# A change to a kernel

A Trainium2 kernel in Tile for eight cores. Each change is traced through the code before it is run; then its result is given, and at the end why.

## The inputs

From the reference program:

~~~python
D_MODEL = 1024
BATCH = 1
SEQ = 512
DEPTH = 1
NSA_HEADS = 8
NSA_KV_GROUPS = 2
NSA_HEAD_DIM = 64
NSA_WIDTH = NSA_HEADS * NSA_HEAD_DIM
NSA_KV_WIDTH = NSA_KV_GROUPS * NSA_HEAD_DIM
CMP_LEN = 32
CMP_STRIDE = 16
CMP_HIDDEN = 256
SEL_BLOCK = 64
SEL_TOPN = 16
WINDOW = 512
Q_BLOCK = 128
ROPE_THETA = 500000.0
ROPE_DIM = NSA_HEAD_DIM // 4
RET_HEADS = 4
RET_QK_DIM = 128
RET_V_DIM = 256
RET_QK_WIDTH = RET_HEADS * RET_QK_DIM
RET_V_WIDTH = RET_HEADS * RET_V_DIM
RET_CHUNK = 128
RET_ROPE_BASE = 10000.0
RMS_EPS = 1e-6
GN_EPS = 1e-6
PROJ_SIZES = (
    NSA_WIDTH,
    NSA_KV_WIDTH,
    NSA_KV_WIDTH,
    NSA_KV_WIDTH,
    NSA_KV_WIDTH,
    NSA_KV_WIDTH,
    NSA_KV_WIDTH,
    NSA_HEADS * 3,
    NSA_WIDTH,
    RET_QK_WIDTH,
    RET_QK_WIDTH,
    RET_V_WIDTH,
    RET_V_WIDTH,
    D_MODEL,
    D_MODEL,
)
PROJ_TOTAL = sum(PROJ_SIZES)
kernel_name = "hybrid_nsa_retention_gated_block"
_drawn_inputs = setup_float32
def setup_float32(seed: int = 0) -> dict:
    key = jax.random.key(0)
    ks = jax.random.split(key, 16)
    f32 = jnp.float32
    nrm = lambda k, shape, fan_in: jax.random.normal(k, shape, f32) * (fan_in ** -0.5)
    cmp_in = CMP_LEN * NSA_HEAD_DIM
    return {
        "x": jax.random.normal(ks[0], (BATCH, SEQ, D_MODEL), f32),
        "norm_pre": 1.0 + 0.05 * jax.random.normal(ks[1], (D_MODEL,), f32),
        "w_in": nrm(ks[2], (D_MODEL, PROJ_TOTAL), D_MODEL),
        "b_nsa_gate": 0.1 * jax.random.normal(ks[3], (NSA_HEADS * 3,), f32),
        "cmp_pe_k": 0.02 * jax.random.normal(ks[4], (CMP_LEN, NSA_HEAD_DIM), f32),
        "cmp_w1_k": nrm(ks[5], (cmp_in, CMP_HIDDEN), cmp_in),
        "cmp_w2_k": nrm(ks[6], (CMP_HIDDEN, NSA_HEAD_DIM), CMP_HIDDEN),
        "cmp_pe_v": 0.02 * jax.random.normal(ks[7], (CMP_LEN, NSA_HEAD_DIM), f32),
        "cmp_w1_v": nrm(ks[8], (cmp_in, CMP_HIDDEN), cmp_in),
        "cmp_w2_v": nrm(ks[9], (CMP_HIDDEN, NSA_HEAD_DIM), CMP_HIDDEN),
        "w_nsa_o": nrm(ks[10], (NSA_WIDTH, D_MODEL), NSA_WIDTH),
        "w_ret_o": nrm(ks[11], (RET_V_WIDTH, D_MODEL), RET_V_WIDTH),
        "w_out": nrm(ks[12], (D_MODEL, D_MODEL), D_MODEL),
        "norm_post": 1.0 + 0.05 * jax.random.normal(ks[13], (D_MODEL,), f32),
    }
def setup_float32(seed=0):
    import zlib
    import numpy as np
    out = dict(_drawn_inputs(seed))
    spreads = {}
    factors = {'b_nsa_gate': 8.0, 'cmp_pe_k': 64.0, 'cmp_pe_v': 8.0}
    for name, (base, spread) in spreads.items():
        noise = np.random.default_rng([zlib.crc32(name.encode()), seed]).standard_normal(out[name].shape)
        drawn = base * np.exp(spread * noise) if base else spread * noise
        out[name] = __import__('jax').numpy.asarray(drawn.astype(out[name].dtype))
    for name, factor in factors.items():
        out[name] = (out[name] * factor).astype(out[name].dtype)
    return out
def setup_inputs():
    return {k: jnp.asarray(v).astype(jnp.bfloat16) for k, v in setup_float32(0).items()}
~~~

## The kernel

This version passes the check below. Lines that stand in the diff are not repeated here, as marked.

~~~python
import math
import numpy as np
# ... lines 3 to 8 stand in the diff
AF = mybir.ActivationFunctionType
AX = mybir.AxisListType
NEG = -1.0e30
def input_shard_spec():
    return {}
def _consts():
    p = np.arange(128)
    ident = np.eye(128)
    cm = np.where(p[None, :] <= p[:, None], 0.0, NEG)
    c = np.arange(32)
    cmpm = np.zeros((128, 4, 32))
    valid = np.zeros((128, 4))
    for b in range(4):
        t = b * 128 + p
        cmpm[:, b, :] = np.where((c[None, :] * 16 + 31 <= t[:, None]) & (c[None, :] < 31), 0.0, NEG)
        valid[:, b] = (t >= 31)
    cA = np.concatenate([ident, cm, cmpm.reshape(128, 128)], axis=1).astype(ml_dtypes.bfloat16)
    pos = np.arange(512, dtype=np.float64)
    rinv = 1.0 / (10000.0 ** np.linspace(0.0, 1.0, 64))
    ra = pos[:, None] * rinv[None, :]
    cosr = np.cos(ra).reshape(4, 128, 64).transpose(1, 0, 2)
    sinr = np.sin(ra).reshape(4, 128, 64).transpose(1, 0, 2)
    ropeR = np.concatenate([cosr, -sinr, sinr], axis=2).astype(ml_dtypes.bfloat16)
    ninv = 1.0 / (500000.0 ** (np.arange(0, 16, 2) / 16.0))
    na = pos[:, None] * ninv[None, :]
    cosn = np.cos(na).reshape(4, 128, 8).transpose(1, 0, 2)
    sinn = np.sin(na).reshape(4, 128, 8).transpose(1, 0, 2)
    cc = np.concatenate([cosn, cosn], axis=2)
    ss = np.concatenate([-sinn, sinn], axis=2)
    ropeN = np.zeros((2, 128, 4, 2, 3, 16))
    for v in range(2):
        for s in range(3):
            if s == 1 and v == 1:
                ropeN[v, :, :, 0, s, :] = 1.0
            else:
                ropeN[v, :, :, 0, s, :] = cc
                ropeN[v, :, :, 1, s, :] = ss
    logg = np.log(1.0 - 2.0 ** (-5.0 - np.arange(4)))
    f = np.arange(512)
    dec = np.zeros((4, 128, 512))
    d = f[None, :] - p[:, None]
    for h in range(4):
# ... lines 51 to 57 stand in the diff
    cA_d, rR_d, rN_d, dec_d, cF_d = _consts()
    cA_t = nc.inline_tensor(cA_d, name="cA_tab")
    rR_t = nc.inline_tensor(rR_d, name="rR_tab")
    rN_t = nc.inline_tensor(rN_d, name="rN_tab")
    dec_t = nc.inline_tensor(dec_d, name="dec_tab")
    cF_t = nc.inline_tensor(cF_d, name="cF_tab")
    sp = nc.sync
    pid = sp.partition_id()
    pidv = nc.vector.partition_id()
    x, w = ins["x"], ins["w_in"]
    wt = w.rearrange("(k p) c -> p k c", p=128)
    with tc.sbuf_pool(name="sb", bufs=1) as sb, \
         tc.sbuf_pool(name="wk", bufs=2) as wk, \
         tc.psum_pool(name="pst", bufs=2) as pst, \
# ... lines 72 to 87 stand in the diff
        g = pid // 4
# ... lines 89 to 113 stand in the diff
                         in_=ins[nm].rearrange("(l d) c -> d l c", d=64)[:, :, bass.ds(i4 * 64, 64)])
# ... lines 115 to 140 stand in the diff
        em = sb.tile([128, 8, 2, 64], BF, name="em")
        eob = sb.tile([128, 8, 64], BF, name="eob")
        eoa = sb.tile([64, 8, 64], BF, name="eoa")
        eo = sb.tile([128, 8, 512], BF, name="eo")
        gps = pst.tile([128, 1024], BF, name="gps", tag="tp")
        nc.tensor.transpose(gps[:, 0:8], gp8[:], ident[0:8, 0:8])
        gp = sb.tile([128, 8], F32, name="gp")
        nc.vector.tensor_copy(gp[:], gps[:, 0:8])
        hT = sb.tile([128, 8, 512], BF, name="hT")
        for b in range(4):
            ssq = wk.tile([128, 1], F32, name="ssq")
            junk = wk.tile([128, 1024], BF, name="junk")
            nc.scalar.activation(junk[:], xb[b][:], AF.Square, accum_out=ssq[:])
            ms = wk.tile([128, 1], F32, name="ms")
            nc.vector.tensor_scalar(ms[:], ssq[:], 1.0 / 1024, 1e-6, ALU.mult, ALU.add)
            r = wk.tile([128, 1], F32, name="r")
            nc.gpsimd.tensor_tensor(r[:], ms[:], mh[:, 0:1], ALU.pow)
            xn = wk.tile([128, 1024], BF, name="xn")
            nc.vector.tensor_scalar(xn[:], xb[b][:], r[:], None, ALU.mult)
            tp = pst.tile([128, 8, 128], BF, name="tp", tag="tp")
# ... lines 161 to 183 stand in the diff
                t2 = wk.tile([128, 3, 16], F32, name="t2")
                nc.vector.tensor_tensor(t1[:], n3[:, :, 0:16], rN[:, b, 0], ALU.mult)
# ... lines 186 to 234 stand in the diff
                    nc.tensor.matmul(ph[s_, 0:31], w1[s_, l, :], kcb[s_, l, :], start=(l == 0), stop=(l == 31), skip_group_check=True)
            hx = sb.tile([128, 31], F32, name="hx")
            nc.vector.tensor_copy(hx[:], ph[:, 0:31])
            h2 = sb.tile([128, 31], F32, name="h2")
            nc.vector.tensor_tensor(h2[:], hx[:], hx[:], ALU.mult)
            c0 = math.sqrt(2.0 / math.pi)
            nc.vector.tensor_scalar(h2[:], h2[:], 0.044715 * c0, c0, ALU.mult, ALU.add)
            nc.vector.tensor_tensor(h2[:], h2[:], hx[:], ALU.mult)
            ht = sb.tile([128, 31], F32, name="ht")
            nc.scalar.activation(ht[:], h2[:], AF.Tanh)
            nc.vector.tensor_scalar(hx[:], hx[:], 0.5, None, ALU.mult)
            hid = sb.tile([128, 32], BF, name="hid")
# ... lines 247 to 252 stand in the diff
                    nc.tensor.matmul(pb[:, 0:323], hT[:, k, b * 128:(b + 1) * 128], wB[:, k, :], start=(k == 0), stop=(k == 7))
                th = wk.tile([128, 192], F32, name="th")
                nc.scalar.activation(th[:], pb[:, 0:192], AF.Tanh, scale=0.5)
                nc.vector.scalar_tensor_tensor(zs[:, b, :], th[:], 1.0, pb[:, 0:192], ALU.add, ALU.mult)
                nc.scalar.copy(vr[:, b, :], pb[:, 192:320])
                nc.vector.tensor_tensor(gl[:, b, :], pb[:, 320:323], bg[:], ALU.add)
# ... lines 259 to 267 stand in the diff
                ps_ = pss.tile([128, 512], F32, name="ps_", tag="s")
                nc.tensor.matmul(ps_[:, 0:n], krT[:, jb * 128:(jb + 1) * 128], qrT[:, jb * 128:512], start=True, stop=True)
                p_ = sb.tile([128, 512], BF, name=f"prt{jb}")
                nc.vector.tensor_tensor(p_[:, 0:n], ps_[:, 0:n], dec[:, 0:n], ALU.mult)
                pt.append(p_)
            po = pso.tile([128, 4, 128], F32, name="po", tag="o")
            bst = sb.tile([128, 4, 6], F32, name="bst")
            mv = sb.tile([128, 4, 2], F32, name="mv")
            for ib in range(4):
                for jb in range(ib + 1):
                    nc.tensor.matmul(po[:, ib, :], pt[jb][:, (ib - jb) * 128:(ib - jb + 1) * 128], vr[:, jb, :],
                                     start=(jb == 0), stop=(jb == ib), skip_group_check=True)
                nc.vector.bn_stats(bst[:, ib, :], po[:, ib, :])
# ... lines 281 to 294 stand in the diff
            mean = sb.tile([128, 4], F32, name="mean")
            dm = sb.tile([128, 4], F32, name="dm")
            va = sb.tile([128, 4], F32, name="va")
            nc.vector.tensor_tensor(mean[:], s2[:, 0, :, 0], s2[:, 1, :, 0], ALU.add)
            nc.vector.tensor_scalar(mean[:], mean[:], 0.5, None, ALU.mult)
            nc.vector.tensor_tensor(dm[:], s2[:, 0, :, 0], s2[:, 1, :, 0], ALU.subtract)
            nc.vector.scalar_tensor_tensor(dm[:], dm[:], 0.25, dm[:], ALU.mult, ALU.mult)
            nc.vector.tensor_tensor(va[:], s2[:, 0, :, 1], s2[:, 1, :, 1], ALU.add)
            nc.vector.tensor_scalar(va[:], va[:], 0.5, 1e-6, ALU.mult, ALU.add)
# ... lines 304 to 389 stand in the diff
                    nc.tensor.matmul(yb[:, c, :], wro[:, R, c * 128:(c + 1) * 128], eob[:, R, :], start=(R == 0), stop=(R == 7), skip_group_check=True)
            mb = sb.tile([128, 8, 64], F32, name="mb")
            nc.vector.scalar_tensor_tensor(mb[:], em[:, :, 1, :], 1.0, yb[:], ALU.add, ALU.mult)
            ya = psp.tile([128, 8, 64], F32, name="ya", tag="pj")
            for c in range(8):
                for R in range(8):
                    nc.tensor.matmul(ya[:, c, :], wno[:, R, c * 128:(c + 1) * 128], eoa[:, R, :], start=(R == 0), stop=(R == 7), skip_group_check=True)
            ma = sb.tile([128, 8, 64], F32, name="ma")
            nc.vector.scalar_tensor_tensor(ma[:], em[:, :, 0, :], 1.0, ya[:], ALU.add, ALU.mult)
            mT = sb.tile([128, 8, 64], BF, name="mT")
            nc.vector.tensor_tensor(mT[:], ma[:], mb[:], ALU.add)
            pf = pss.tile([128, 512], F32, name="pf", tag="s")
            for c in range(8):
                for hf in range(2):
                    nc.tensor.matmul(pf[64 * hf:64 * hf + 64, :], mT[:, c, :], wou[:, c, hf * 512:(hf + 1) * 512],
                                     start=(c == 0), stop=(c == 7), skip_group_check=True)
            fss = sb.tile([128, 1], F32, name="fss")
            fj = sb.tile([128, 512], F32, name="fj")
            nc.scalar.activation(fj[:], pf[:], AF.Square, accum_out=fss[:])
            ft = sb.tile([128, 512], F32, name="ft")
            nc.vector.tensor_tensor(ft[:], pf[:], gpo[:], ALU.mult)
            pq = pso.tile([128, 1], F32, name="pq", tag="o")
            nc.tensor.matmul(pq[:], pairm, fss[:], start=True, stop=True)
            fm = sb.tile([128, 1], F32, name="fm")
            nc.vector.tensor_scalar(fm[:], pq[:], 1.0 / 1024, 16e-6, ALU.mult, ALU.add)
            fr = sb.tile([128, 1], F32, name="fr")
# ... lines 416 to 422 stand in the diff
~~~

## The check

Each version is built for the chip and then run in the instruction-level simulator with its race detector on. The run must end, and the outputs must be finite and agree with the reference within bounds. A version can fail by a data race, a semaphore race, a deadlock, NaN or inf, wrong values, a read of memory that it has not written, or a refusal by the build. The simulator fills memory that was never written with NaN and refuses most reads of bytes that still belong to an earlier tile. Tile gives a tile its slot at its first write; tiles of one tag take their slots in the order in which the code first writes them, while other ready work may be reordered; a deadlock over slots is found when the kernel is built. The race detector takes semaphore waits and drains, with what follows from them, as order. Queue order serves between TensorE's matmuls and transposes, except in the row-tile case below; on another engine it does not order a compute instruction's write after an earlier compute instruction's read, whatever the distance. It also counts as data races, when nothing orders them, two engines on one PSUM bank and 32-partition quadrant, reads included; two matmuls from different row tiles of one tiling mode into one bank and quadrant; and two Pool instructions in which different Q7 cores both read or both write the same 16 partitions, the cores being counted from each operand's start partition. A wait on an engine's compute instruction covers its earlier compute instructions. Most reads of SBUF or PSUM bytes last written under another tensor's name are refused, padding included.

## Change 1, to the kernel above

~~~diff
--- before.py
+++ after.py
@@ -3,6 +3,7 @@
 import ml_dtypes
 from concourse import mybir
 import concourse.bass as bass
+from concourse.libnrt import PhysicalAddress, get_dma_mask_from_physical, logical_to_physical_core_id
 BF = mybir.dt.bfloat16
 F32 = mybir.dt.float32
 ALU = mybir.AluOpType
@@ -51,7 +52,7 @@
         dec[h] = np.where(d >= 0, np.exp(np.maximum(d, 0) * logg[h]), 0.0) * (128.0 ** -0.5)
     pair = (p[:, None] % 64 == p[None, :] % 64).astype(np.float32)
     cF = np.concatenate([pair, valid], axis=1).astype(np.float32)
-    return (cA, ropeR.reshape(128, 4 * 192), ropeN.astype(np.float32).reshape(2, 128, 384),
+    return (cA, ropeR.reshape(128, 4 * 192), ropeN.astype(ml_dtypes.bfloat16).reshape(2, 128, 384),
             dec.astype(ml_dtypes.bfloat16), cF)
 def kernel(tc, ins, outs):
     nc = tc.nc
@@ -72,16 +73,12 @@
          tc.psum_pool(name="psp", bufs=2) as psp, \
          tc.psum_pool(name="pss", bufs=2) as pss, \
          tc.psum_pool(name="pso", bufs=2) as pso:
-        xb = []
-        for b in range(4):
-            t = sb.tile([128, 1024], BF, name=f"x{b}")
-            (sp if b % 2 == 0 else nc.scalar).dma_start(out=t[:], in_=x[0, b * 128:(b + 1) * 128, :])
-            xb.append(t)
+        gp8 = sb.tile([8, 128], BF, name="gp8")
         cA = sb.tile([128, 384], BF, name="cA")
-        nc.scalar.dma_start(out=cA[:], in_=cA_t[:, :])
         ident, cmask = cA[:, 0:128], cA[:, 128:256]
-        gp8 = sb.tile([8, 128], BF, name="gp8")
-        nc.scalar.dma_start(out=gp8[:], in_=ins["norm_pre"].rearrange("(k p) -> k p", p=128))
+        xb = [sb.tile([128, 1024], BF, name=f"x{b}") for b in range(4)]
+        def xl(eng, b):
+            eng.dma_start(out=xb[b][:], in_=x[0, b * 128:(b + 1) * 128, :])
         wA = sb.tile([128, 8, 512], BF, name="wA")
         wB = sb.tile([128, 8, 323], BF, name="wB")
         wM = sb.tile([128, 8, 256], BF, name="wM")
@@ -89,25 +86,23 @@
         h = pid // 2
         i4 = pid % 4
         def wl(dst, off, n):
-            sp.dma_start(out=dst, in_=wt[:, :, bass.ds(off, n)])
+            return sp.dma_start(out=dst, in_=wt[:, :, bass.ds(off, n)])
+        xl(nc.scalar, 0)
+        nc.scalar.dma_start(out=cA[:], in_=cA_t[:, :])
+        nc.scalar.dma_start(out=gp8[:], in_=ins["norm_pre"].rearrange("(k p) -> k p", p=128))
+        xl(sp, 1)
+        xl(sp, 2)
+        xl(sp, 3)
+        rN = sb.tile([128, 4, 2, 3, 16], BF, name="rN")
+        wl(wA[:, :, 64:128], 768 + (i4 % 2) * 256 + (i4 // 2) * 128 + g * 64, 64)
         wl(wA[:, :, 0:64], pid * 64, 64)
-        wl(wA[:, :, 64:128], 768 + (i4 % 2) * 256 + (i4 // 2) * 128 + g * 64, 64)
         wl(wA[:, :, 128:192], 512 + g * 64, 64)
         wl(wA[:, :, 192:256], 640 + g * 64, 64)
+        sp.dma_start(out=rN[:].rearrange("p b a s c -> p (b a s c)"), in_=rN_t[bass.ds(i4 // 2, 1), :, :].rearrange("o p c -> p (o c)"))
         wl(wA[:, :, 256:384], 1816 + h * 128, 128)
         wl(wA[:, :, 384:512], 2328 + h * 128, 128)
         rR = sb.tile([128, 4, 192], BF, name="rR")
-        nc.scalar.dma_start(out=rR[:], in_=rR_t[:, :].rearrange("p (b c) -> p b c", b=4))
-        rN = sb.tile([128, 4, 2, 3, 16], F32, name="rN")
-        sp.dma_start(out=rN[:].rearrange("p b a s c -> p (b a s c)"), in_=rN_t[bass.ds(i4 // 2, 1), :, :].rearrange("o p c -> p (o c)"))
-        wl(wB[:, :, 0:64], 1304 + pid * 64, 64)
-        wl(wB[:, :, 64:192], 3864 + pid * 128, 128)
-        wl(wB[:, :, 192:320], 2840 + pid * 128, 128)
-        wl(wB[:, :, 320:323], 1280 + pid * 3, 3)
-        wl(wM[:, :, 0:128], 4888 + pid * 128, 128)
-        wl(wM[:, :, 128:256], 5912 + pid * 128, 128)
-        bg = sb.tile([128, 3], BF, name="bg")
-        sp.dma_start(out=bg[:], in_=ins["b_nsa_gate"][bass.ds(pid * 3, 3)].partition_broadcast(128))
+        sp.dma_start(out=rR[:], in_=rR_t[:, :].rearrange("p (b c) -> p b c", b=4))
         w1 = sb.tile([128, 32, 64], BF, name="w1")
         for q, nm in enumerate(("cmp_w1_k", "cmp_w1_v")):
             sp.dma_start(out=w1[64 * q:64 * q + 64, :, :],
@@ -115,26 +110,44 @@
         pe8 = sb.tile([32, 128], BF, name="pe8")
         w2 = sb.tile([128, 4, 64], BF, name="w2")
         for q, s in enumerate("kv"):
-            nc.scalar.dma_start(out=pe8[:, 64 * q:64 * q + 64], in_=ins["cmp_pe_" + s][:, :])
-            nc.scalar.dma_start(out=w2[64 * q:64 * q + 64, :, :], in_=ins["cmp_w2_" + s].rearrange("(j p) d -> p j d", p=64))
+            sp.dma_start(out=pe8[:, 64 * q:64 * q + 64], in_=ins["cmp_pe_" + s][:, :])
+        wl(wB[:, :, 192:320], 2840 + pid * 128, 128)
+        wl(wB[:, :, 64:192], 3864 + pid * 128, 128)
+        wl(wB[:, :, 0:64], 1304 + pid * 64, 64)
+        wl(wB[:, :, 320:323], 1280 + pid * 3, 3)
+        for q, s in enumerate("kv"):
+            sp.dma_start(out=w2[64 * q:64 * q + 64, :, :], in_=ins["cmp_w2_" + s].rearrange("(j p) d -> p j d", p=64))
         dec = sb.tile([128, 512], BF, name="dec")
         sp.dma_start(out=dec[:], in_=dec_t[bass.ds(h, 1), :, :].rearrange("o p c -> p (o c)"))
+        bg = sb.tile([128, 3], BF, name="bg")
+        sp.dma_start(out=bg[:], in_=ins["b_nsa_gate"][bass.ds(pid * 3, 3)].partition_broadcast(128))
         cF = sb.tile([128, 132], F32, name="cF")
-        nc.scalar.dma_start(out=cF[:], in_=cF_t[:, :])
+        sp.dma_start(out=cF[:], in_=cF_t[:, :])
         pairm, valid = cF[:, 0:128], cF[:, 128:132]
+        wl(wM[:, :, 0:128], 4888 + pid * 128, 128)
+        wl(wM[:, :, 128:256], 5912 + pid * 128, 128)
+        wro = sb.tile([128, 8, 1024], BF, name="wro")
         wno = sb.tile([64, 8, 1024], BF, name="wno")
-        nc.scalar.dma_start(out=wno[:], in_=ins["w_nsa_o"].rearrange("(r p) c -> p r c", p=64))
-        wro = sb.tile([128, 8, 1024], BF, name="wro")
-        nc.scalar.dma_start(out=wro[:], in_=ins["w_ret_o"].rearrange("(r p) c -> p r c", p=128))
         wou = sb.tile([128, 8, 1024], BF, name="wou")
-        nc.scalar.dma_start(out=wou[:], in_=ins["w_out"].rearrange("(r p) c -> p r c", p=128))
+        late = []
+        for q in range(4):
+            late.append(sp.dma_start(out=wro[:, 2 * q:2 * q + 2, :], in_=ins["w_ret_o"].rearrange("(r p) c -> p r c", p=128)[:, 2 * q:2 * q + 2, :]))
+        for q in range(2):
+            late.append(sp.dma_start(out=wno[:, 4 * q:4 * q + 4, :], in_=ins["w_nsa_o"].rearrange("(r p) c -> p r c", p=64)[:, 4 * q:4 * q + 4, :]))
+        for q in range(4):
+            late.append(sp.dma_start(out=wou[:, 2 * q:2 * q + 2, :], in_=ins["w_out"].rearrange("(r p) c -> p r c", p=128)[:, 2 * q:2 * q + 2, :]))
         xo = sb.tile([128, 512], BF, name="xo")
         gpo = sb.tile([128, 512], BF, name="gpo")
         for q in range(2):
-            sp.dma_start(out=xo[64 * q:64 * q + 64, :], in_=x[0, bass.ds(pid * 64, 64), q * 512:(q + 1) * 512])
-            nc.scalar.dma_start(out=gpo[64 * q:64 * q + 64, :], in_=ins["norm_post"][q * 512:(q + 1) * 512].partition_broadcast(64))
+            late.append(sp.dma_start(out=xo[64 * q:64 * q + 64, :], in_=x[0, bass.ds(pid * 64, 64), q * 512:(q + 1) * 512]))
+            late.append(sp.dma_start(out=gpo[64 * q:64 * q + 64, :], in_=ins["norm_post"][q * 512:(q + 1) * 512].partition_broadcast(64)))
         mh = sb.tile([128, 4], F32, name="mh")
         nc.gpsimd.memset(mh[:], -0.5)
+        wz = sb.tile([128, 512], BF, name="wz")
+        nc.gpsimd.memset(wz[:], 0.0)
+        wps = pso.tile([128, 512], F32, name="wps", tag="o")
+        for q in range(8):
+            nc.tensor.matmul(wps[:], wz[:, 0:128], wz[:], start=True, stop=True)
         ekv = sb.tile([128, 8, 4, 64], BF, name="ekv")
         ehid = sb.tile([128, 8, 32], BF, name="ehid")
         est = sb.tile([128, 8, 8], F32, name="est")
@@ -161,23 +174,21 @@
             for k in range(8):
                 nc.tensor.transpose(tp[:, k, :], xn[:, k * 128:(k + 1) * 128], ident)
             hs = hT[:, :, b * 128:(b + 1) * 128]
-            nc.vector.tensor_tensor(hs[:, 0:5, :], tp[:, 0:5, :], gp[:, 0:5].unsqueeze(2).to_broadcast([128, 5, 128]), ALU.mult)
-            for k in range(5, 8):
+            nc.vector.tensor_tensor(hs[:, 0:6, :], tp[:, 0:6, :], gp[:, 0:6].unsqueeze(2).to_broadcast([128, 6, 128]), ALU.mult)
+            for k in range(6, 8):
                 nc.scalar.activation(hs[:, k, :], tp[:, k, :], AF.Copy, scale=gp[:, k:k + 1])
         with tc.collective(replica_groups=[list(range(8))],
                            shared_outs=[ekv[:], ehid[:], est[:], em[:], eob[:], eoa[:], eo[:]], sems=7) as cc:
             def bcast(dst, src, i, **kw):
                 n = cc.remote_dma_broadcast_einops(dst, src, remote_sem=cc.sems[i], **kw)
+                trig = cc.last_trigger
                 cc.wait_inc(cc.sems[i], n, acquire=[dst])
+                return trig
             qkv = sb.tile([128, 4, 4, 64], BF, name="qkv")
-            qkr = sb.tile([128, 4, 256], BF, name="qkr")
-            zs = sb.tile([128, 4, 192], BF, name="zs")
-            vr = sb.tile([128, 4, 128], BF, name="vr")
-            gl = sb.tile([128, 4, 3], F32, name="gl")
             for b in range(4):
                 pa = psp.tile([128, 512], F32, name="pa", tag="pj")
                 for k in range(8):
-                    nc.tensor.matmul(pa[:], hT[:, k, b * 128:(b + 1) * 128], wA[:, k, :], start=(k == 0), stop=(k == 7))
+                    nc.tensor.matmul(pa[:, 0:256], hT[:, k, b * 128:(b + 1) * 128], wA[:, k, 0:256], start=(k == 0), stop=(k == 7))
                 nc.scalar.copy(qkv[:, :, b, :], pa[:, 0:256].rearrange("p (s c) -> p s c", s=4))
                 n3 = pa[:, 0:192].rearrange("p (s c) -> p s c", s=3)
                 t1 = wk.tile([128, 3, 16], F32, name="t1")
@@ -186,49 +197,69 @@
                 nc.vector.tensor_tensor(t2[:, :, 0:8], n3[:, :, 8:16], rN[:, b, 1, :, 0:8], ALU.mult)
                 nc.vector.tensor_tensor(t2[:, :, 8:16], n3[:, :, 0:8], rN[:, b, 1, :, 8:16], ALU.mult)
                 nc.vector.tensor_tensor(qkv[:, 0:3, b, 0:16], t1[:], t2[:], ALU.add)
-                u = wk.tile([128, 4, 64], BF, name="u")
-                v = wk.tile([128, 2, 2, 64], BF, name="v")
-                r4 = pa[:, 256:512].rearrange("p (s c) -> p s c", s=4)
-                r22 = pa[:, 256:512].rearrange("p (a s c) -> p a s c", a=2, s=2)
-                nc.vector.tensor_tensor(u[:], r4, rR[:, b:b + 1, 0:64].to_broadcast([128, 4, 64]), ALU.mult)
-                for s in range(2):
-                    nc.vector.tensor_tensor(v[:, :, s, :], r22[:, :, 1 - s, :],
-                                            rR[:, b:b + 1, 64 + 64 * s:128 + 64 * s].to_broadcast([128, 2, 64]), ALU.mult)
-                nc.vector.tensor_tensor(qkr[:, b, :], u[:].rearrange("p a c -> p (a c)"), v[:].rearrange("p a s c -> p (a s c)"), ALU.add)
-            bcast(ekv[:], qkv[:, 1], 0, repeat="R p b c -> S p R b c")
+            trig_kv = bcast(ekv[:], qkv[:, 1], 0, repeat="R p b c -> S p R b c")
             qT = sb.tile([128, 512], BF, name="qT")
             cT = sb.tile([128, 512], BF, name="cT")
-            qrT = sb.tile([128, 512], BF, name="qrT")
-            krT = sb.tile([128, 512], BF, name="krT")
-            tq = pst.tile([128, 2, 512], BF, name="tq", tag="tp")
-            for b in range(4):
-                s_ = slice(b * 128, (b + 1) * 128)
-                nc.tensor.transpose(tq[:, 0, s_], qkr[:, b, 0:128], ident)
-                nc.tensor.transpose(tq[:, 1, s_], qkr[:, b, 128:256], ident)
-            nc.scalar.copy(qrT[:], tq[:, 0, :])
-            nc.scalar.copy(krT[:], tq[:, 1, :])
-            tc_ = pst.tile([128, 2, 512], BF, name="tc_", tag="tp")
             qcs = sb.tile([128, 4, 2, 128], BF, name="qcs")
-            nc.gpsimd.tensor_copy(qcs[:, :, 0, 0:64], qkv[:, 0])
-            nc.gpsimd.tensor_copy(qcs[:, :, 0, 64:128], qkv[:, 0])
+            nc.vector.tensor_copy(qcs[:, :, 0, 0:64], qkv[:, 0])
+            nc.vector.tensor_copy(qcs[:, :, 0, 64:128], qkv[:, 0])
             nc.gpsimd.tensor_copy(qcs[:, :, 1, 0:64], qkv[:, 2])
             nc.gpsimd.tensor_copy(qcs[:, :, 1, 64:128], qkv[:, 3])
-            for b in range(4):
-                s_ = slice(b * 128, (b + 1) * 128)
-                nc.tensor.transpose(tc_[:, 0, s_], qcs[:, b, 0, :], ident)
-                nc.tensor.transpose(tc_[:, 1, s_], qcs[:, b, 1, :], ident)
+            tc_ = pst.tile([128, 2, 512], BF, name="tc_", tag="tp")
+            for b in range(4):
+                nc.tensor.transpose(tc_[:, 0, b * 128:(b + 1) * 128], qcs[:, b, 0, :], ident)
             nc.scalar.activation(qT[:], tc_[:, 0, :], AF.Copy, scale=0.125)
+            for b in range(4):
+                nc.tensor.transpose(tc_[:, 1, b * 128:(b + 1) * 128], qcs[:, b, 1, :], ident)
+            nc.scalar.copy(cT[:], tc_[:, 1, :])
+            KK = sb.tile([128, 4, 2, 64], BF, name="KK")
+            VV = sb.tile([128, 2, 4, 64], BF, name="VV")
+            g4 = (pidv // 4) * 4
+            nc.vector.tensor_copy(KK[:].rearrange("p b r c -> p r b c"), ekv[:, bass.ds(g4, 2)])
+            nc.vector.tensor_copy(VV[:], ekv[:, bass.ds(g4 + 2, 2)])
+            tk = pst.tile([128, 512], BF, name="tk", tag="tp")
+            for b in range(4):
+                nc.tensor.transpose(tk[:, b * 128:(b + 1) * 128], KK[:, b].rearrange("p r c -> p (r c)"), ident)
+            KT = sb.tile([128, 512], BF, name="KT")
+            nc.scalar.copy(KT[:], tk[:])
+            osw = sb.tile([128, 4, 2, 64], F32, name="osw")
+            L = sb.tile([128, 4, 2], F32, name="L")
+            for qb in range(4):
+                po2 = pso.tile([128, 2, 64], F32, name="po2", tag="o")
+                nm = wk.tile([128, 2], F32, name="nm")
+                n = (qb + 1) * 128
+                q_ = slice(qb * 128, n)
+                Ss = []
+                for r in range(2):
+                    s_ = slice(64 * r, 64 * r + 64)
+                    S = pss.tile([128, 512], F32, name="S", tag="s")
+                    nc.tensor.matmul(S[:, 0:n], qT[s_, q_], KT[s_, 0:n], start=True, stop=False, skip_group_check=True)
+                    Ss.append(S)
+                for r in range(2):
+                    nc.tensor.matmul(Ss[r][:, q_], ident, cmask, start=False, stop=True, skip_group_check=True)
+                for r in range(2):
+                    S = Ss[r]
+                    nc.vector.tensor_reduce(nm[:, r:r + 1], S[:, 0:n], AX.X, ALU.max, negate=True)
+                    P = wk.tile([128, 512], BF, name="P", tag=f"P{r}")
+                    nc.scalar.activation(P[:, 0:n], S[:, 0:n], AF.Exp, bias=nm[:, r:r + 1], accum_out=L[:, qb, r:r + 1])
+                    tp2 = pst.tile([128, 512], BF, name="tp2", tag="tp")
+                    for kb in range(qb + 1):
+                        nc.tensor.transpose(tp2[:, kb * 128:(kb + 1) * 128], P[:, kb * 128:(kb + 1) * 128], ident)
+                    PT = wk.tile([128, 512], BF, name="PT", tag=f"PT{r}")
+                    nc.vector.tensor_copy(PT[:, 0:n], tp2[:, 0:n])
+                    for kb in range(qb + 1):
+                        nc.tensor.matmul(po2[:, r, :], PT[:, kb * 128:(kb + 1) * 128], VV[:, r, kb, :], start=(kb == 0), stop=(kb == qb), skip_group_check=True)
+                nc.scalar.copy(osw[:, qb], po2[:])
             pps = pst.tile([128, 1024], BF, name="pps", tag="tp")
             nc.tensor.transpose(pps[:, 0:32], pe8[:], ident[0:32, 0:32])
             peT = sb.tile([128, 32], F32, name="peT")
             nc.vector.tensor_copy(peT[:], pps[:, 0:32])
-            nc.vector.tensor_copy(cT[:], tc_[:, 1, :])
             kcb = sb.tile([128, 32, 31], BF, name="kcb")
             for hf in range(2):
                 src = cT[:, hf * 16:hf * 16 + 496].rearrange("p (c l) -> p l c", l=16)
-                nc.vector.tensor_tensor(kcb[:, hf * 16:hf * 16 + 16, :], src,
+                (nc.vector if hf == 0 else nc.gpsimd).tensor_tensor(kcb[:, hf * 16:hf * 16 + 16, :], src,
                                         peT[:, hf * 16:hf * 16 + 16].unsqueeze(2).to_broadcast([128, 16, 31]), ALU.add)
-            ph = pso.tile([128, 512], F32, name="ph", tag="o")
+            ph = psp.tile([128, 512], F32, name="ph", tag="pj")
             for l in range(32):
                 for q in range(2):
                     s_ = slice(64 * q, 64 * q + 64)
@@ -247,6 +278,32 @@
             nc.vector.memset(hid[:, 31:32], 0.0)
             nc.vector.scalar_tensor_tensor(hid[:, 0:31], ht[:], 1.0, hx[:], ALU.add, ALU.mult)
             bcast(ehid[:], hid[:], 1, repeat="R p c -> S p R c")
+            qkr = sb.tile([128, 4, 256], BF, name="qkr")
+            for b in range(4):
+                pr = psp.tile([128, 512], F32, name="pr", tag="pj")
+                for k in range(8):
+                    nc.tensor.matmul(pr[:, 0:256], hT[:, k, b * 128:(b + 1) * 128], wA[:, k, 256:512], start=(k == 0), stop=(k == 7))
+                u = wk.tile([128, 4, 64], BF, name="u")
+                v = wk.tile([128, 2, 2, 64], BF, name="v")
+                r4 = pr[:, 0:256].rearrange("p (s c) -> p s c", s=4)
+                r22 = pr[:, 0:256].rearrange("p (a s c) -> p a s c", a=2, s=2)
+                nc.vector.tensor_tensor(u[:], r4, rR[:, b:b + 1, 0:64].to_broadcast([128, 4, 64]), ALU.mult)
+                for s in range(2):
+                    nc.vector.tensor_tensor(v[:, :, s, :], r22[:, :, 1 - s, :],
+                                            rR[:, b:b + 1, 64 + 64 * s:128 + 64 * s].to_broadcast([128, 2, 64]), ALU.mult)
+                nc.gpsimd.tensor_tensor(qkr[:, b, :], u[:].rearrange("p a c -> p (a c)"), v[:].rearrange("p a s c -> p (a s c)"), ALU.add)
+            qrT = sb.tile([128, 512], BF, name="qrT")
+            krT = sb.tile([128, 512], BF, name="krT")
+            tq = pst.tile([128, 2, 512], BF, name="tq", tag="tp")
+            for b in range(4):
+                s_ = slice(b * 128, (b + 1) * 128)
+                nc.tensor.transpose(tq[:, 0, s_], qkr[:, b, 0:128], ident)
+                nc.tensor.transpose(tq[:, 1, s_], qkr[:, b, 128:256], ident)
+            nc.scalar.copy(qrT[:], tq[:, 0, :])
+            nc.scalar.copy(krT[:], tq[:, 1, :])
+            zs = sb.tile([128, 4, 192], BF, name="zs")
+            vr = sb.tile([128, 4, 128], BF, name="vr")
+            gl = sb.tile([128, 4, 3], F32, name="gl")
             for b in range(4):
                 pb = psp.tile([128, 512], F32, name="pb", tag="pj")
                 for k in range(8):
@@ -259,9 +316,6 @@
             gsg = sb.tile([128, 4, 3], F32, name="gsg")
             nc.scalar.activation(gsg[:], gl[:], AF.Tanh, scale=0.5)
             nc.vector.tensor_scalar(gsg[:], gsg[:], 0.5, 0.5, ALU.mult, ALU.add)
-            g3 = sb.tile([128, 4, 3], F32, name="g3")
-            nc.vector.tensor_copy(g3[:, :, 0:2], gsg[:, :, 1:3])
-            nc.vector.tensor_tensor(g3[:, :, 2], gsg[:, :, 0], valid, ALU.mult)
             pt = []
             for jb in range(4):
                 n = (4 - jb) * 128
@@ -281,14 +335,61 @@
                 nc.vector.bn_aggr(mv[:, ib, :], bst[:, ib, :])
             osb = sb.tile([128, 4, 128], F32, name="osb")
             nc.scalar.copy(osb[:], po[:])
-            bcast(est[:], mv[:].rearrange("p b c -> p (b c)"), 2, repeat="R p c -> S p R c")
-            ms_ = sb.tile([128, 2, 512], BF, name="ms_")
-            for a in range(2):
-                pm = psp.tile([128, 512], F32, name="pm", tag="pj")
-                for k in range(8):
-                    nc.tensor.matmul(pm[:], wM[:, k, a * 128:(a + 1) * 128], hT[:, k, :], start=(k == 0), stop=(k == 7))
-                nc.scalar.activation(ms_[:, a, :], pm[:], AF.Tanh, scale=0.5)
-            bcast(em[:], ms_[:], 3, rearrange="R p a (S t) -> S p R a t")
+            trig_st = bcast(est[:], mv[:].rearrange("p b c -> p (b c)"), 2, repeat="R p c -> S p R c")
+            hg = sb.tile([128, 4, 32], BF, name="hg")
+            nc.vector.tensor_copy(hg[:], ehid[:, bass.ds(g4, 4), :])
+            pk = pso.tile([128, 512], F32, name="pk", tag="o")
+            for j in range(4):
+                nc.tensor.matmul(pk[0:64, 0:32], w2[0:64, j, :], hg[0:64, j, :], start=(j == 0), stop=(j == 3), skip_group_check=True)
+            for j in range(4):
+                nc.tensor.matmul(pk[0:32, 64:128], hg[64:128, j, :], w2[64:128, j, :], start=(j == 0), stop=(j == 3), skip_group_check=True)
+            kcT = sb.tile([64, 32], BF, name="kcT")
+            vc = sb.tile([32, 64], BF, name="vc")
+            nc.vector.tensor_copy(kcT[:], pk[0:64, 0:32])
+            nc.vector.tensor_copy(vc[:], pk[0:32, 64:128])
+            Sc = pss.tile([128, 4, 32], F32, name="Sc", tag="s")
+            nc.tensor.matmul(Sc[:].rearrange("p b c -> p (b c)"), ident, cA[:, 256:384], start=True, stop=False, skip_group_check=True)
+            for qb in range(4):
+                nc.tensor.matmul(Sc[:, qb, :], qT[0:64, qb * 128:(qb + 1) * 128], kcT[:], start=False, stop=(qb == 3), skip_group_check=True)
+            mc = sb.tile([128, 4], F32, name="mc")
+            nc.vector.tensor_reduce(mc[:], Sc[:], AX.X, ALU.max)
+            Sx = sb.tile([128, 4, 32], F32, name="Sx")
+            nc.vector.tensor_tensor(Sx[:], Sc[:], mc[:].unsqueeze(2).to_broadcast([128, 4, 32]), ALU.subtract)
+            Pc = sb.tile([128, 4, 32], BF, name="Pc")
+            nc.scalar.activation(Pc[:], Sx[:], AF.Exp)
+            Lc = sb.tile([128, 4], F32, name="Lc")
+            nc.vector.tensor_reduce(Lc[:], Pc[:], AX.X, ALU.add)
+            tpc = pst.tile([32, 512], BF, name="tpc", tag="tp")
+            for qb in range(4):
+                nc.tensor.transpose(tpc[:, qb * 128:(qb + 1) * 128], Pc[:, qb, :], ident)
+            PcT = sb.tile([32, 512], BF, name="PcT")
+            nc.scalar.copy(PcT[:], tpc[:])
+            poc = pso.tile([128, 4, 64], F32, name="poc", tag="o")
+            for qb in range(4):
+                nc.tensor.matmul(poc[:, qb, :], PcT[:, qb * 128:(qb + 1) * 128], vc[:], start=True, stop=True, skip_group_check=True)
+            rc = sb.tile([128, 4], F32, name="rc")
+            nc.vector.reciprocal(rc[:], Lc[:])
+            nc.vector.tensor_tensor(rc[:], rc[:], valid, ALU.mult)
+            nc.vector.tensor_tensor(rc[:], rc[:], gsg[:, :, 0], ALU.mult)
+            rl = sb.tile([128, 4, 2], F32, name="rl")
+            nc.vector.reciprocal(rl[:], L[:])
+            nc.vector.tensor_tensor(rl[:], rl[:], gsg[:, :, 1:3], ALU.mult)
+            oc = sb.tile([128, 4, 64], F32, name="oc")
+            nc.vector.tensor_tensor(oc[:], poc[:], rc[:].unsqueeze(2).to_broadcast([128, 4, 64]), ALU.mult)
+            ow = sb.tile([128, 4, 2, 64], F32, name="ow")
+            nc.gpsimd.tensor_tensor(ow[:].rearrange("p b r c -> p (b r) c"), osw[:].rearrange("p b r c -> p (b r) c"),
+                                    rl[:].rearrange("p b r -> p (b r)").unsqueeze(2).to_broadcast([128, 8, 64]), ALU.mult)
+            o2 = sb.tile([128, 4, 64], F32, name="o2")
+            nc.vector.tensor_tensor(o2[:], ow[:, :, 0], ow[:, :, 1], ALU.add)
+            nc.vector.tensor_tensor(o2[:], o2[:], oc[:], ALU.add)
+            oa = sb.tile([128, 4, 64], BF, name="oa")
+            nc.vector.tensor_tensor(oa[:], o2[:], zs[:, :, 0:64], ALU.mult)
+            toa = pst.tile([64, 512], BF, name="toa", tag="tp")
+            for b in range(4):
+                nc.tensor.transpose(toa[:, b * 128:(b + 1) * 128], oa[:, b, :], ident)
+            oaT = sb.tile([64, 512], BF, name="oaT")
+            nc.scalar.copy(oaT[:], toa[:])
+            bcast(eoa[:], oaT[:], 5, rearrange="R p (S t) -> S p R t")
             s2 = sb.tile([128, 2, 4, 2], F32, name="s2")
             nc.vector.tensor_copy(s2[:].rearrange("p r b c -> p (r b c)"),
                                   est[:, bass.ds((pidv // 2) * 2, 2), :].rearrange("p r c -> p (r c)"))
@@ -304,86 +405,26 @@
             nc.vector.tensor_tensor(va[:], va[:], dm[:], ALU.add)
             rs = sb.tile([128, 4], F32, name="rs")
             nc.gpsimd.tensor_tensor(rs[:], va[:], mh[:], ALU.pow)
+            nmr = sb.tile([128, 4], F32, name="nmr")
+            nc.vector.scalar_tensor_tensor(nmr[:], mean[:], -1.0, rs[:], ALU.mult, ALU.mult)
+            on = sb.tile([128, 4, 128], BF, name="on")
+            for b in range(4):
+                nc.scalar.activation(on[:, b, :], osb[:, b, :], AF.Identity, bias=nmr[:, b:b + 1], scale=rs[:, b:b + 1])
             ob = sb.tile([128, 4, 128], BF, name="ob")
-            for b in range(4):
-                tb = wk.tile([128, 128], F32, name="tb")
-                nc.vector.tensor_scalar(tb[:], osb[:, b, :], mean[:, b:b + 1], rs[:, b:b + 1], ALU.subtract, ALU.mult)
-                nc.vector.tensor_tensor(ob[:, b, :], tb[:], zs[:, b, 64:192], ALU.mult)
+            nc.vector.tensor_tensor(ob[:], on[:], zs[:, :, 64:192], ALU.mult)
             tob = pst.tile([128, 512], BF, name="tob", tag="tp")
             for b in range(4):
                 nc.tensor.transpose(tob[:, b * 128:(b + 1) * 128], ob[:, b, :], ident)
             obT = sb.tile([128, 512], BF, name="obT")
             nc.scalar.copy(obT[:], tob[:])
             bcast(eob[:], obT[:], 4, rearrange="R p (S t) -> S p R t")
-            KK = sb.tile([128, 4, 2, 64], BF, name="KK")
-            VV = sb.tile([128, 2, 4, 64], BF, name="VV")
-            g4 = (pidv // 4) * 4
-            nc.vector.tensor_copy(KK[:].rearrange("p b r c -> p r b c"), ekv[:, bass.ds(g4, 2)])
-            nc.vector.tensor_copy(VV[:], ekv[:, bass.ds(g4 + 2, 2)])
-            tk = pst.tile([128, 512], BF, name="tk", tag="tp")
-            for b in range(4):
-                nc.tensor.transpose(tk[:, b * 128:(b + 1) * 128], KK[:, b].rearrange("p r c -> p (r c)"), ident)
-            KT = sb.tile([128, 512], BF, name="KT")
-            nc.scalar.copy(KT[:], tk[:])
-            hg = sb.tile([128, 4, 32], BF, name="hg")
-            nc.vector.tensor_copy(hg[:], ehid[:, bass.ds(g4, 4), :])
-            pk = pso.tile([128, 512], F32, name="pk", tag="o")
-            for j in range(4):
-                nc.tensor.matmul(pk[0:64, 0:31], w2[0:64, j, :], hg[0:64, j, 0:31], start=(j == 0), stop=(j == 3), skip_group_check=True)
-            for j in range(4):
-                nc.tensor.matmul(pk[0:31, 64:128], hg[64:128, j, 0:31], w2[64:128, j, :], start=(j == 0), stop=(j == 3), skip_group_check=True)
-            kcT = sb.tile([64, 32], BF, name="kcT")
-            vc = sb.tile([32, 64], BF, name="vc")
-            nc.vector.tensor_copy(kcT[:, 0:31], pk[0:64, 0:31])
-            nc.vector.tensor_copy(vc[0:31, :], pk[0:31, 64:128])
-            oa = sb.tile([128, 4, 64], BF, name="oa")
-            for qb in range(4):
-                po3 = pso.tile([128, 3, 64], F32, name="po3", tag="o")
-                L = wk.tile([128, 3], F32, name="L")
-                nm = wk.tile([128, 3], F32, name="nm")
-                n = (qb + 1) * 128
-                q_ = slice(qb * 128, n)
-                for r in range(2):
-                    s_ = slice(64 * r, 64 * r + 64)
-                    S = pss.tile([128, 512], F32, name="S", tag="s")
-                    nc.tensor.matmul(S[:, 0:n], qT[s_, q_], KT[s_, 0:n], start=True, stop=False, skip_group_check=True)
-                    nc.tensor.matmul(S[:, q_], ident, cmask, start=False, stop=True, skip_group_check=True)
-                    nc.vector.tensor_reduce(nm[:, r:r + 1], S[:, 0:n], AX.X, ALU.max, negate=True)
-                    P = wk.tile([128, 512], BF, name="P")
-                    nc.scalar.activation(P[:, 0:n], S[:, 0:n], AF.Exp, bias=nm[:, r:r + 1], accum_out=L[:, r:r + 1])
-                    tp2 = pst.tile([128, 512], BF, name="tp2", tag="tp")
-                    for kb in range(qb + 1):
-                        nc.tensor.transpose(tp2[:, kb * 128:(kb + 1) * 128], P[:, kb * 128:(kb + 1) * 128], ident)
-                    PT = wk.tile([128, 512], BF, name="PT")
-                    nc.vector.tensor_copy(PT[:, 0:n], tp2[:, 0:n])
-                    for kb in range(qb + 1):
-                        nc.tensor.matmul(po3[:, r, :], PT[:, kb * 128:(kb + 1) * 128], VV[:, r, kb, :], start=(kb == 0), stop=(kb == qb), skip_group_check=True)
-                Sc = pss.tile([128, 512], F32, name="Sc", tag="s")
-                nc.tensor.matmul(Sc[:, 0:31], qT[0:64, q_], kcT[:, 0:31], start=True, stop=False, skip_group_check=True)
-                nc.tensor.matmul(Sc[:, 0:31], ident, cA[:, 256 + 32 * qb:256 + 32 * qb + 31], start=False, stop=True, skip_group_check=True)
-                nc.vector.tensor_reduce(nm[:, 2:3], Sc[:, 0:31], AX.X, ALU.max, negate=True)
-                Pc = wk.tile([128, 32], BF, name="Pc")
-                nc.scalar.activation(Pc[:, 0:31], Sc[:, 0:31], AF.Exp, bias=nm[:, 2:3], accum_out=L[:, 2:3])
-                tpc = pst.tile([32, 128], BF, name="tpc", tag="tp")
-                nc.tensor.transpose(tpc[0:31, :], Pc[:, 0:31], ident)
-                PcT = wk.tile([32, 128], BF, name="PcT")
-                nc.vector.tensor_copy(PcT[0:31, :], tpc[0:31, :])
-                nc.tensor.matmul(po3[:, 2, :], PcT[0:31, :], vc[0:31, :], start=True, stop=True, skip_group_check=True)
-                gf = wk.tile([128, 3], F32, name="gf")
-                nc.vector.reciprocal(gf[:], L[:])
-                gq = wk.tile([128, 3], F32, name="gq")
-                nc.vector.tensor_tensor(gq[:], gf[:], g3[:, qb, :], ALU.mult)
-                oacc = wk.tile([128, 64], F32, name="oacc")
-                nc.vector.tensor_scalar(oacc[:], po3[:, 0, :], gq[:, 0:1], None, ALU.mult)
-                nc.vector.scalar_tensor_tensor(oacc[:], po3[:, 1, :], gq[:, 1:2], oacc[:], ALU.mult, ALU.add)
-                nc.vector.scalar_tensor_tensor(oacc[:], po3[:, 2, :], gq[:, 2:3], oacc[:], ALU.mult, ALU.add)
-                nc.vector.tensor_tensor(oa[:, qb, :], oacc[:], zs[:, qb, 0:64], ALU.mult)
-            toa = pst.tile([64, 512], BF, name="toa", tag="tp")
-            for b in range(4):
-                nc.tensor.transpose(toa[:, b * 128:(b + 1) * 128], oa[:, b, :], ident)
-            oaT = sb.tile([64, 512], BF, name="oaT")
-            nc.scalar.copy(oaT[:], toa[:])
-            bcast(eoa[:], oaT[:], 5, rearrange="R p (S t) -> S p R t")
+            ms_ = sb.tile([128, 2, 512], BF, name="ms_")
+            for a in range(2):
+                pm = psp.tile([128, 512], F32, name="pm", tag="pj")
+                for k in range(8):
+                    nc.tensor.matmul(pm[:], wM[:, k, a * 128:(a + 1) * 128], hT[:, k, :], start=(k == 0), stop=(k == 7))
+                nc.scalar.activation(ms_[:, a, :], pm[:], AF.Tanh, scale=0.5)
+            bcast(em[:], ms_[:], 3, rearrange="R p a (S t) -> S p R a t")
             yb = psp.tile([128, 8, 64], F32, name="yb", tag="pj")
             for c in range(8):
                 for R in range(8):
@@ -416,7 +457,16 @@
             nc.gpsimd.tensor_tensor(fr[:], fm[:], mh[:, 0:1], ALU.pow)
             res = sb.tile([128, 512], BF, name="res")
             nc.vector.scalar_tensor_tensor(res[:], ft[:], fr[:], xo[:], ALU.mult, ALU.add)
-            bcast(eo[:], res[:], 6, repeat="R p c -> S p R c")
+            for arm in tc.SwitchCoreId([mybir.EngineType.Pool], n=256):
+                rank = arm.logical % 8
+                dphys = logical_to_physical_core_id(arm.logical - rank, arm.node_id_4 & 1, trn_type="TRN2")
+                pa_ = PhysicalAddress.from_phys(dphys)
+                cc.remote_dma(eo[:, rank, :], res[:], remote_sem=cc.sems[6], pid=pa_.pnc, routing_id=pa_.rid,
+                              dma_engine_mask=get_dma_mask_from_physical(arm.pa.phys, dphys))
+                if rank == 0:
+                    cc.wait_inc(cc.sems[6], 4 * 16 + 4 * 8, acquire=[eo[:]])
+        for d in late[4:]:
+            tc.add_manual_dep(d.ins, trig_kv.ins.name, mybir.DependencyInfo(mybir.DependencyClass.Sync, mybir.DependencyReason.DATA), reason="pace weights")
         ov = outs[0][0].rearrange("(r t) (q c) -> q t r c", t=64, q=2)
         for q in range(2):
             (sp if q == 0 else nc.scalar).dma_start(out=ov[q], in_=eo[64 * q:64 * q + 64])
~~~

### Trace

1. The diff, hunk by hunk.
 - Import of three address helpers.
 - `ropeN` becomes bf16 in the table, and tile `rN` becomes BF.
 - Loads are reordered, most onto `sp`. `wro`, `wno`, `wou`, `xo`, `gpo` are split and kept in `late`.
 - `wz` is added, with eight matmuls into `wps` (tag "o").
 - The `hs` split moves from 5/3 to 6/2, and `bcast` returns `cc.last_trigger`.
 - `pa` is cut to 256 columns; the other 256 go to a later `pr` (tag "pj").
 - `tc_` is filled in two halves. Window/selected attention (`S`, `P`, `PT`, `po2`, `osw`, `L`) moves ahead of compression. `ph` moves to "pj", and half of `kcb` and the `qkr` add move to Pool.
 - Compressed attention is batched over 32 columns (`pk`, `Sc`, `tpc`, `poc`), and gates become `rc`, `rl`.
 - The `ob` normalisation uses Identity. Broadcast order is now 0, 1, 2, 5, 4, 3.
 - Semaphore 6 becomes a gather to rank 0 with wait `4 * 16 + 4 * 8`. `late[4:]` gets manual dependencies on `trig_kv`.

2. `rN`. The source row is 384 bf16 and the tile row is 4*2*3*16 = 384 bf16. The DMA is on `sp`, where a cast would be illegal; both sides are bf16, so it is a plain copy. In `n3[:, :, 0:16] * rN[:, b, 0]` PSUM is one input only.

3. Loads. Every piece still has a writer: `late` has 4 `wro`, 2 `wno`, 4 `wou` and 4 `xo`/`gpo` DMAs. The `wro` ranges 0:2, 2:4, 4:6, 6:8 cover 8; `wno` 0:4, 4:8 covers 8. `pe8`, `w2`, `rR`, `bg`, `cF`, `dec` are each still written. `valid` and `pairm` are views of `cF`.

4. Can `late[4:]` waiting on the first broadcast trigger lock up? The trigger needs `qkv`, hence `hT`, `wA[:, :, 0:256]`, `rN` and `ident`. All those loads precede `late` in SP order. The waiting DMAs feed `yb`, `ya`, `pf`, `ft`, `res`, all after the trigger. The only later `sp` work printed is the output DMA. The edge runs from an earlier-traced instruction to a later one, but the graph has no cycle. Builder handling of such an edge is not visible.

5. PSUM space: four pools of two one-bank tags, 8 banks. `po2` uses 512 B, `Sc` 512 B, `poc` 1 KiB, `tc_` 2*512*2 = 2 KiB: each one bank.

6. Slots. Tag "tp": gps, tp x4, tc_, tk, tp2 x8, pps, tq, tpc, toa, tob. `tk` waits for `ekv`, and `pps` comes behind it. Does any core withhold its `ekv` until something after `tk`? No: broadcast 0 is issued from `qkv` before any of that, on all eight cores. Tag "s": at qb=0 S0 and S1 take both slots; qb=1's S0 needs only S0's reduce and exp, which precede it. At qb=3 the same holds, then `ps_`. Tag "o": wps (never read), po2 x4, po, pk, poc, pq; each is evacuated before its second successor. Tag "pj": pa x4, ph, pr x4, pb x4, pm x2, yb, ya, without a backward need.

7. Row tiles. `Ss[0]` uses rows 0-63 and `Ss[1]` rows 64-127, but each has its own bank. The mask matmul is K=128, a different mode. `ph[s_]` pairs row tile q with output partitions of the same q: different quadrants. `pk`: the first group is K=64, M=64 on rows 0-63, the second K=64, M=32 on rows 64-127, in one bank and quadrant. Is this one tiling mode? The column sizes are 64 and 32, so the modes differ; 31 columns rounded to the same 32 before, so the change alters no mode. `Sc` queries all use `qT[0:64]`; `poc` all use rows 0-31.

8. Accumulation. `po2` at qb=3: r=0 runs kb 0..3, then r=1 starts and clears the bank's bits; the Trainium skill says on its PSUM page that bits are cleared, not data, and r=0 is complete. `Sc`: one `start=True` matmul writes all 128 columns, then four `start=False` add 32 columns each. No start falls between.

9. Column 31. `hid[:, 31:32]` is memset to 0 and the broadcast sends 32 columns, so `hg`, `kcT`, `vc` are fully written. The mask has `c < 31`, so column 31 gets -1e30 and its exp is 0. For t < 31 all 32 scores are -1e30 (small scores are absorbed in fp32), `Sx` is 0, `Lc` is 32 and `valid` zeroes the row. No NaN arises.

10. Gates: `rc` uses gate 0 with `valid`, `rl` gates 1:3 over `L[:, qb, r]`. This equals the removed `g3` order. `oc` has one PSUM input; `ow` on Pool reads `osw` and `rl`, both SBUF.

11. Pool operands: `cT`, `peT`, `kcb`, `u`, `v`, `qkr` are SBUF and start at partition 0, so each Q7 core keeps its 16 partitions. `on` = osb*rs + (-mean*rs), equal to the removed subtract-multiply, rounded to bf16 once more.

12. SBUF. The largest residents are wro, wno, wou 16 KiB each, and xb, hT, wA, eo 8 KiB each. The new tiles add around 10 KiB per partition, and the total stays under 208 KiB.

13. The gather. Each arm sends `res` to `eo[:, rank, :]` of rank 0; eight ranks fill eight rows. Rank 0 waits for 96. Is 96 the whole total? It presumes four senders with 16 engine increments and four with 8. The engine mask from physical ids fits a two-die chip of four cores each, but the helper is not printed, and the Trainium skill does not say how masked remote DMAs count. If all posted 16, 96 of 128 could be met early.

14. Cores 1-7: the `ov` DMAs read `eo`, which nobody writes there now. Their output copies would hold fill values. Whether those copies are compared or the read refused is not shown. The explicit `if rank == 0` fits an output taken from the first core; `acquire=[eo[:]]` orders rank 0's reads after the wait.

15. Weighing. No certain fault is found in the attention rewrite. The riskiest access is the output read of `eo`; on rank 0 it is closed by `cc.wait_inc(cc.sems[6], 4 * 16 + 4 * 8, acquire=[eo[:]])`, provided that the masks give 16 and 8. The chief alternative is a never-written `eo` on the other cores, then a wrong count. A pass is the forecast.

Verdict before the run: it passes the check (chance of passing: 69 in 100).

### Result

The version read memory that it had not written, or went out of bounds.

~~~text
concourse.bass_interp.WorkerFailure: Worker process crashed during simulation: 2 (exit code 1), 3 (exit code 1), 4 (exit code 1), 5 (exit code 1), 6 (exit code 1), 7 (exit code 1), 8 (exit code 1)
Worker 2 raised RuntimeError: Attempt to read data for sbuf tensor eo_200 (id: 36) accessed memory that's uninitialized
(The other workers' errors are in this exception's `raised`, and on stderr.)
~~~

## Trying a fix

Step 14 found this fault: workers 2 to 8 fit its cores 1-7, and worker 2's `eo_200` is the `eo` that the `ov` copies read. Every core still owes a full output, so the rank-0 gather is undone: only a send to all ranks fills every `eo`.

~~~diff
--- before.py
+++ after.py
@@ -458,12 +458,5 @@
             res = sb.tile([128, 512], BF, name="res")
             nc.vector.scalar_tensor_tensor(res[:], ft[:], fr[:], xo[:], ALU.mult, ALU.add)
-            for arm in tc.SwitchCoreId([mybir.EngineType.Pool], n=256):
-                rank = arm.logical % 8
-                dphys = logical_to_physical_core_id(arm.logical - rank, arm.node_id_4 & 1, trn_type="TRN2")
-                pa_ = PhysicalAddress.from_phys(dphys)
-                cc.remote_dma(eo[:, rank, :], res[:], remote_sem=cc.sems[6], pid=pa_.pnc, routing_id=pa_.rid,
-                              dma_engine_mask=get_dma_mask_from_physical(arm.pa.phys, dphys))
-                if rank == 0:
-                    cc.wait_inc(cc.sems[6], 4 * 16 + 4 * 8, acquire=[eo[:]])
+            bcast(eo[:], res[:], 6, repeat="R p c -> S p R c")
         for d in late[4:]:
             tc.add_manual_dep(d.ins, trig_kv.ins.name, mybir.DependencyInfo(mybir.DependencyClass.Sync, mybir.DependencyReason.DATA), reason="pace weights")
~~~

Each rank pushes `res` to all eight cores, so all eight rows of `eo` are written everywhere, and `acquire=[dst]` holds each core's `ov` reads until the announced count. The passing kernel used this same line, and slot 6 stays single-use. The crash came at the output copies, so seven workers had already executed the attention rewrite. What may still be hidden is a race report or a value error from the reordered loads, the batched compression or the manual dependencies; that is a modest risk. Chance of passing: 85 in 100.

The patched version passed the check.

The pass confirms that a broadcast gives every core's `eo` a writer and cures the fault; the patched version was not run on a chip. It gives up the gather to rank 0 and its count of 96. The cause says "only a send to all ranks fills every `eo`", but a local write would fill those bytes too. "Every core still owes a full output" is a guess: no printed line shows which cores' outputs are compared. The forecast's claim that seven workers "had already executed the attention rewrite" is an inference that the message does not state.

## Why change 1 failed

The rule is the check's own: a version can fail by a read of memory that it has not written, whether or not the value is compared. Before the change, `bcast(eo[:], res[:], 6, repeat="R p c -> S p R c")` protected the `ov` copies by pushing into every core's `eo`. The `wait_inc` inside the arms writes no bytes. On a chip the seven cores would likely output stale bytes (not run).

The trace in hindsight. Step 14 reached the place and then left it open with "Whether those copies are compared or the read refused is not shown." The second half was shown: the check names such a read as a failure. The `ov` loop stands outside the `SwitchCoreId` arms and has no test on `rank`, so the read happens on every core. Step 15 should have ranked this fault first instead of calling it "the chief alternative".

The `if rank == 0` was taken as evidence that only the first core's output matters, which bears on the value question but not on the read.

Step 13's doubt about 96 stays open: the patched version no longer uses that count, so its pass says nothing about it.

Step 5's "four pools of two one-bank tags" should read four pools with one tag of two slots each; the total of 8 banks stands. Step 4 says that all the loads the trigger needs precede `late` "in SP order"; `cA`, which holds `ident`, `gp8` and the first `x` block are loaded on `nc.scalar`. Its conclusion stands, since no `late` load is on that queue. Step 4 also counts `yb` among the tiles that the waiting DMAs feed. `yb` reads `wro`, whose four loads are `late[0:4]` and carry no manual dependency. Step 1 calls `xo` and `gpo` newly split, but both were already loaded in two halves.

To carry over. When a broadcast into a buffer becomes a gather to one core, list the reads of that buffer that every other core still executes, inside its arm or outside the switch, and find who writes those bytes there before the read. A DMA copy that reads an SBUF tile with no writer fails this check even if its value is never compared.
